# A change to a kernel

A Trainium2 kernel in raw Bass. Each change is traced through the code before it is run; then its result is given, and at the end why.

## The inputs

From the reference program:

~~~python
D_MODEL = 1024
BATCH = 1
SEQ = 256
DEPTH = 2
N_MEM = 256
EPS = 1e-6
NEG = -1e30
NSA_HEAD_DIM = 64
NSA_HEADS = (D_MODEL // 2) // NSA_HEAD_DIM
NSA_KV_GROUPS = 2
NSA_Q_WIDTH = NSA_HEADS * NSA_HEAD_DIM
NSA_KV_WIDTH = NSA_KV_GROUPS * NSA_HEAD_DIM
L_CMP = 32
D_CMP = 16
CMP_HIDDEN = 2 * NSA_HEAD_DIM
L_SLC = 64
N_SLC_SEL = 16
WINDOW = 512
Q_BLOCK = 128
FORCE_BONUS = 1.0e3
SGU_WIDTH = D_MODEL // 4
SGU_GROUPS = 4
SGU_CHUNK = 128
POOL_WIDTH = D_MODEL // 4
POOL_WINDOWS = (2, 4, 8, 16)
N_BRANCH = 3
IN_SPLITS = (NSA_Q_WIDTH, 6 * NSA_KV_WIDTH, 3 * NSA_HEADS, 2 * SGU_WIDTH, POOL_WIDTH, N_BRANCH * D_MODEL)
IN_WIDTH = NSA_Q_WIDTH + 6 * NSA_KV_WIDTH + 3 * NSA_HEADS + 2 * SGU_WIDTH + POOL_WIDTH + N_BRANCH * D_MODEL
XA_HEADS = 4
XA_HEAD_DIM = 128
XA_WIDTH = XA_HEADS * XA_HEAD_DIM
PEER_HEADS = 8
PEER_KEYS = 128
PEER_EXPERTS = PEER_KEYS * PEER_KEYS
PEER_QDIM = 128
PEER_TOPK = 16
PEER_BLOCK = 128
kernel_name = "hybrid_nsa_sgu_pool_peer_block"
~~~

The reference program's inputs, by name, type and shape:

~~~text
x: float32 [1, 256, 1024]
mem: float32 [1, 256, 1024]
mix_norm: float32 [2, 1024]
w_in: float32 [2, 1024, 5144]
nsa_q_norm: float32 [2, 64]
nsa_k_norm: float32 [2, 3, 64]
cmp_pe: float32 [2, 2, 32, 64]
cmp_w1: float32 [2, 2, 32, 64, 128]
cmp_w2: float32 [2, 2, 128, 64]
sgu_ln_g: float32 [2, 256]
sgu_ln_b: float32 [2, 256]
sgu_w: float32 [2, 4, 128, 128]
sgu_b: float32 [2, 4, 128]
pool_w: float32 [2, 4, 64, 64]
pool_scale: float32 [2, 256]
lift_a: float32 [2, 512, 1024]
lift_b: float32 [2, 256, 1024]
lift_c: float32 [2, 256, 1024]
w_out: float32 [2, 1024, 1024]
xa_norm: float32 [2, 1024]
mem_norm: float32 [2, 1024]
xa_wq: float32 [2, 1024, 512]
xa_wk: float32 [2, 1024, 512]
xa_wv: float32 [2, 1024, 512]
xa_q_norm: float32 [2, 128]
xa_k_norm: float32 [2, 128]
xa_wo: float32 [2, 512, 1024]
ffn_norm: float32 [2, 1024]
peer_wq: float32 [2, 1024, 1024]
peer_keys1: float32 [2, 128, 64]
peer_keys2: float32 [2, 128, 64]
peer_u: float32 [2, 16384, 1024]
peer_v: float32 [2, 16384, 1024]
~~~

## The kernel

This version passes the check below. Parts that the changes do not touch are left out, as marked.

~~~python
from contextlib import ExitStack
import numpy as np
import concourse.bass as bass
from concourse import mybir
F32 = mybir.dt.float32
F32R = mybir.dt.float32r
BF16 = mybir.dt.bfloat16
U32 = mybir.dt.uint32
ALU = mybir.AluOpType
ACT = mybir.ActivationFunctionType
AX = mybir.AxisListType
P = 128
DEPTH, D, S, MEM = 2, 1024, 256, 256
EPS, NEG = 1e-6, -1e30
HEADS, DK, KVG = 8, 64, 2
PAIRS = HEADS // 2
L_CMP, D_CMP, CMP_HID = 32, 16, 128
N_CMP = (S - L_CMP) // D_CMP + 1
NP_ = 16
SGU_W, SGU_G, POOL_W = 256, 4, 256
WINDOWS = (2, 4, 8, 16)
XH, XD = 4, 128
PH, KEYS, TOPK = 8, 128, 16
T = S // P
KD = D // P
COL = 512
LOWEST = -3.0e38
PER_CHUNK = 2
SLOTS = 4
RAW = 4
HELD = RAW * PER_CHUNK
BLOCKS = (["mem_k", "mem_v", "z_q", "z_kv0", "z_kv1", "z_sgu"] + [f"z_m{i}" for i in range(6)]
          + ["lift_b0", "lift_c0", "lift_a0", "lift_b1", "lift_c1", "lift_a1"]
          + ["out0", "out1", "xq", "xo0", "xo1", "pq0", "pq1"])
DEPTH_OF = {"lift_a": 4, "lift_b": 2, "lift_c": 2, "xo": 4}
ROWS = dict(mem_k=("mem", 0), mem_v=("mem", 0), lift_a=("br", 0), lift_b=("br", 4), lift_c=("br", 6), out=("mg", 0),
            xq=("xa", 0), xo=("xo", 0), pq=("fu", 0))
SECOND = ("mg", "fu")
def pieces_of(block):
    return DEPTH_OF.get(block.rstrip("01"), KD)
ORDER = [(b, k) for b in BLOCKS for k in range(pieces_of(b))]
_at = ORDER.index(("out0", 0))
ORDER[_at:_at + 2 * KD] = [(b, 4 * half + k) for half in range(2) for b in ("out0", "out1") for k in range(4)]
PROJ = len(ORDER)
U_PIECES = V_PIECES = KEYS * 2
PIECES = PROJ + U_PIECES + V_PIECES
CHUNKS = PIECES // PER_CHUNK
LAST = {b: ORDER.index((b, pieces_of(b) - 1)) + 1 for b in BLOCKS}
SHARED = PROJ + U_PIECES + V_PIECES // 2
PARITY = {b: i % 2 for i, b in enumerate(BLOCKS)}
assert PROJ % HELD == 0
USES = [(f"mem_T{i}", i) for i in range(4)] + [(f"mix_T{i}", i) for i in range(4)]
# ... lines 53 to 55 left out
UNITS = [(t, br, j) for t in range(T) for br in range(2) for j in range(PAIRS)]
# ... lines 57 to 67 left out
XUNITS = [(t, j) for t in range(T) for j in range(XH // 2)]
# ... lines 69 to 78 left out
USES += [(f"ps0_{i}", i) for i in range(4)] + [(f"ps1_{i}", i) for i in range(4)]
USES += [("slot_T0", 0), ("slot_T1", 1)]
G_TOK = 8
G_STEPS = S // G_TOK
HALF = KEYS // 2
LOAD_AT, NORM_AT, MEM_AT = HALF + 4, HALF + 12, (HALF + 20, HALF + 28, HALF + 36, HALF + 44)
PARTS = 3
EXP_AT, SLOTS_AT = 52, 56
assert 2 * G_STEPS == HALF
C_MIX, C_XA, C_FFN, C_MEM = 0, 8, 16, 24
C_QN, C_KN, C_XQN, C_XKN, C_PSC, C_SB, C_END = 32, 33, 36, 37, 38, 40, 44
K_ID, K_IO, K_CM, K_CN, K_C1, K_BM, K_I16 = 0, 128, 256, 512, 544, 576, 584
K_END = K_I16 + 16 + 1
OWN = [("memx", T * D), ("xn", T * D), ("mk", T * 512), ("mv", T * 512), ("mkT", XH * MEM), ("zkv", T * 768),
# ... lines 93 to 96 left out
REUSE = {"zq": ("memx", 0), "sg": ("memx", 1024), "rawd": ("mk", 0), "dT": ("mk", 0), "o": ("knd", 0),
# ... lines 98 to 100 left out
OFF = {}
# ... lines 102 to 105 left out
for _name, (_first, _in) in REUSE.items():
    OFF[_name] = OFF[_first] + _in
assert min(OFF["rout"], OFF["topi"]) >= KEYS * S // 2
BIG = KEYS * S
assert _o <= BIG, _o
class Signal:
    def __init__(self, sem, per, primed=0):
        self.sem, self.per, self.primed, self.sent = sem, per, primed, 0
    def value(self, layer, k):
        return layer * self.per + (k + self.primed)
def trunk(nc, x, mem, stream, cols, parb, parr, lnrow, zgw, consts, pm, tril, out):
    ctx = ExitStack()
    with ctx:
        def sb(name, shape, dt=F32):
            return ctx.enter_context(nc.sbuf_tensor(name, shape, dt))
        def sem(name):
            return ctx.enter_context(nc.semaphore(name))
        raw = sb("raw", [P, RAW, PER_CHUNK, COL])
        w_hi = sb("w_hi", [P, SLOTS, COL], F32R)
        w_lo = sb("w_lo", [P, SLOTS, COL], F32R)
        X = sb("X", [P, T, D])
        h_hi = sb("h_hi", [P, KD, S], F32R)
        h_lo = sb("h_lo", [P, KD, S], F32R)
        big = sb("big", [P, BIG])
        eg = sb("eg", [P, 2, 2, S], F32R)
        cst = sb("cst", [P, K_END])
        col = sb("col", [P, C_END])
        zg_hi = sb("zg_hi", [P, KD, 24], F32R)
        zg_lo = sb("zg_lo", [P, KD, 24], F32R)
        zeros = sb("zeros", [P, 128], BF16)
        iota_b = sb("iota_b", [P, P], BF16)
        hot_b = sb("hot_b", [P, G_TOK, KEYS], BF16)
        hot_w0 = sb("hot_w0", [P, G_TOK, PARTS, HALF], BF16)
        h2_lo = sb("h2_lo", [P, KD // 2, S], F32R)
        sel = sb("sel", [P, 5 * 256])
        topv, topf = sel[:, 0:256], sel[:, 256:512]
        cv = sel[:, 512:768].rearrange("p (t h k) -> p t h k", t=T, h=PH)
        ab = sel[:, 768:1280].rearrange("p (w t h k) -> p w t h k", w=2, t=T, h=PH)
        st = sb("st", [P, 96])
        tblw = cst[:, K_END - 1:K_END]
        def region(name, size, *dims):
            v = big[:, OFF[name]:OFF[name] + size]
            if not dims:
                return v
            names = "abcde"[:len(dims)]
            return v.rearrange(f"p ({' '.join(names)}) -> p {' '.join(names)}", **dict(zip(names[1:], dims[1:])))
        memx, xn, junk = (region(n, T * D, T, D) for n in ("memx", "xn", "junk"))
        mk, mv, zq, sg, ot, xo, tmp = (region(n, T * 512, T, 512) for n in ("mk", "mv", "zq", "sg", "o", "xo", "tmp"))
        mkT = region("mkT", XH * MEM, XH, MEM)
        zkv = region("zkv", T * 768, T, 6, 128)
        zp = region("zp", T * POOL_W, T, POOL_W)
        gates = region("gates", T * 3072, T, 3072)
        ng = region("ng", T * 24, T, 24)
        rawd = region("rawd", T * 512, T, 4, 2, DK)
# ... lines 160 to 188 left out
        kcd = cm[:, 320:448].rearrange("p (a d) -> p a d", a=2)
        KcB = cm[:, 448:512].rearrange("p (g h n) -> p g h n", g=2, h=2)
        sc = cm[:, 512:768].rearrange("p (t h n) -> p t h n", t=2, h=8)
        pcT = cm[:, 768:1024].rearrange("p (t s) -> p t s", t=2)
        h2_hi = eg[:, :, :, :].rearrange("p a b s -> p (a b) s")
        rout = region("rout", 2048)
        topi = region("topi", PH * 2 * 16).bitcast(U32)
        def rows_of(tag, kt):
            return (h2_hi, h2_lo) if tag in SECOND and kt < KD // 2 else (h_hi, h_lo)
        xqt, xqT = zq, region("qT", XH * S, XH, S)
        experts = big[:, :].rearrange("p (a t) -> p a t", t=S)
        ident = cst[:, K_ID:K_ID + P]
        iota = cst[:, K_IO:K_IO + P]
        cmask = cst[:, K_CM:K_CM + 256]
        cneg = cst[:, K_CN:K_CN + 32].rearrange("p (t n) -> p t n", t=2)
        cone = cst[:, K_C1:K_C1 + 32].rearrange("p (t n) -> p t n", t=2)
        bmask = cst[:, K_BM:K_BM + 8]
        iota16 = cst[:, K_I16:K_I16 + 16]
        rs = rout[:, :].rearrange("p (h f k) -> p h f k", h=PH, f=2)
        cand = rout[:, :].rearrange("p (h i j) -> p h i j", h=PH, i=TOPK)
        onehot = rout[:, :].rearrange("p (m j) -> p m j", j=TOPK)
        slots = topv.bitcast(BF16)
        slot_a, slot_b = slots[:, 0:S], slots[:, S:2 * S]
        slot_w = sel[:, 512:768]
        slot_parts = sel[:, 768:1280].bitcast(BF16)[:, 0:PARTS * S].rearrange("p (c t) -> p c t", c=PARTS)
        hot_a = topf.bitcast(BF16).rearrange("p (t a) -> p t a", t=G_TOK)
        hot_w = (hot_w0[:, :, :, :], sel[:, 512:1280].bitcast(BF16).rearrange("p (t c a) -> p t c a", t=G_TOK, c=PARTS))
        tv = topv[:, :].rearrange("p (h f k) -> p h f k", h=PH, f=2)
        ti = topi[:, :].rearrange("p (h f k) -> p h f k", h=PH, f=2)
        tf = topf[:, :].rearrange("p (h f k) -> p h f k", h=PH, f=2)
        iab = topv[:, :].rearrange("p (w m) -> p w m", w=2)
        ci = topi[:, 0:128]
        cia = topi[:, 128:256]
        ssm = st[:, 0:2]
        ssx = st[:, 2:4]
        ssh = st[:, 4:28]
        coef = st[:, 28:36]
        nmx = st[:, 36:40].rearrange("p (r h) -> p r h", r=2)
        bns = st[:, 40:52].rearrange("p (t s) -> p t s", t=2)
        mvr = st[:, 52:56].rearrange("p (t s) -> p t s", t=2)
        xsq = st[:, 90:94]
        ssk = st[:, 56:57]
        cmx = st[:, 58:74]
        sums = st[:, 74:90].rearrange("p (r h) -> p r h", r=2)
        acc = ctx.enter_context(nc.psum_tensor("acc", [P, 4, COL], F32))
        aux = ctx.enter_context(nc.psum_tensor("aux", [P, 4, COL], F32))
        upper = aux[:, 2:4, :].rearrange("p b c -> p (b c)")
        parts_ps = upper[:, 0:PARTS * S].rearrange("p (c t) -> p c t", c=PARTS)
        iota_ps = upper[:, PARTS * S:PARTS * S + P]
        chunk_in = [sem(f"chunk_in{r}") for r in range(RAW)]
        hi_ready = sem("hi_ready")
        lo_ready = sem("lo_ready")
        lo_shared = sem("lo_shared")
        used = sem("used")
        PER = dict(
            layer_free=2,
            mem_in=32, params=16 * 6,
            mem_n=1, mem_hi=4,
            x_sq=3, x_mean=3, x_sqrt=3, xn_ready=2,
            hi_T=26, yrows_ready=1,
            mk_mean=1, mk_sqrt=1, mk_n=1,
            zg_split=1, rawd_ready=1, qk_mean=1, qk_sqrt=1, knd_ready=1, qn_ready=1, blk_ready=1,
            hidrep=1, kc_mean=1, kc_sqrt=1, kcd_ready=1,
            sgw_ready=1, ln_mean=1, ln_sqrt=1, vn_ready=1, ob_ready=1,
            cs_ready=1, cs_exp=1, pc_ready=1,
            s_ready=len(UNITS), p_exp=len(UNITS), o_ready=1, merged_ready=2,
            xq_mean=1, xq_sqrt=1, xs_ready=len(XUNITS), xo_ready=1,
            cv_ready=1, w_exp=1, w_ready=1,
            u_out=KEYS, hot_a_made=2 * G_STEPS, hot_b_made=2 * G_STEPS, hot_w_made=2 * G_STEPS, g_full=2 * G_STEPS, g_out=2 * G_STEPS,
            eg_hi=KEYS, eg_ready=KEYS, v_out=1,
            acc_free0=sum(v == 0 for v in PARITY.values()), acc_free1=sum(v == 1 for v in PARITY.values()))
        PRIMED = dict(layer_free=2, u_out=4, g_out=2, acc_free0=1, acc_free1=1)
# ... lines 261 to 276 left out
        def bank(name):
            return aux[:, turn[name][0], :]
        class Engine:
            def __init__(self, eng, layer, own=None):
                self.e, self.layer, self.own, self.n, self.ahead = eng, layer, own, 0, 0
            def value(self, s, k):
                return s.value(self.layer, k + self.ahead * s.per)
            def wait(self, name, k=None):
                s = sig[name]
                self.e.wait_ge(s.sem, self.value(s, s.per if k is None else k))
            def wait_filled(self, use):
                b, j = turn[use]
                self.e.wait_ge(filled[b].sem, self.value(filled[b], j + 1))
            def wait_drained(self, use):
                b, j = turn[use]
                self.e.wait_ge(drained[b].sem, self.value(drained[b], j + 1))
            def wait_bank_free(self, use):
                b, j = turn[use]
                self.e.wait_ge(drained[b].sem, self.value(drained[b], j))
            def wait_block(self, block):
                i = BLOCKS.index(block)
                s = sig[f"acc_free{i % 2}"]
                self.e.wait_ge(s.sem, self.value(s, i // 2 + 1))
            def wait_pieces(self, n):
                self.e.wait_ge(used, self.layer * PIECES + (SLOTS + n))
            def settle(self):
                self.e.sem_inc(settled, 1)
            def step(self, ins, name=None, drains=None, block=None):
                if drains is not None:
                    b, j = turn[drains]
                    ins.then_inc(drained[b].sem, 1)
                    drained[b].sent += 1
                    self.wait_drained(drains)
                elif block is not None:
                    s = sig[f"acc_free{BLOCKS.index(block) % 2}"]
                    ins.then_inc(s.sem, 1)
                    s.sent += 1
                    self.wait_block(block)
                elif name is not None:
                    s = sig[name]
                    ins.then_inc(s.sem, 1)
                    s.sent += 1
                    self.e.wait_ge(s.sem, self.value(s, s.sent))
                else:
                    self.n += 1
                    ins.then_inc(self.own, 1)
                    self.e.wait_ge(self.own, self.n)
        def forget(count, *signals):
            for s in signals:
                s.sent -= count
        block = ctx.enter_context(nc.Block())
        @block.sync
        def _(sp):
            with sp.Fori(0, DEPTH * CHUNKS // RAW) as i:
                for r in range(RAW):
                    sp.wait_ge(lo_ready, i * (RAW * PER_CHUNK) + (r + 1) * PER_CHUNK)
                    sp.dma_start(raw[:, r], stream[bass.ds(i * RAW + r, 1)].rearrange(
                        "o p (k c) -> p (o k) c", c=COL)).then_inc(chunk_in[r], 16)
            sp.wait_ge(sig["layer_free"].sem, sig["layer_free"].value(DEPTH, 0))
            sp.dma_start(out.rearrange("(t p) d -> p t d", p=P), X[:]).then_inc(out_done, 16)
            sp.wait_ge(out_done, 16)
        @block.gpsimd
        def _(pool):
            pool.sem_inc(lo_ready, HELD)
            with pool.Fori(0, DEPTH) as layer:
                for first, end in ((0, SHARED), (SHARED, PIECES)):
                    with pool.Fori(0, (end - first) // HELD) as i:
                        for k in range(HELD):
# ... lines 345 to 351 left out
                            nc.gpsimd.tensor_tensor(w_lo[:, k % SLOTS, :], raw[:, k // PER_CHUNK, k % PER_CHUNK, :],
                                                    w_hi[:, k % SLOTS, :].bitcast(F32), ALU.subtract).then_inc(lo_ready, 1)
        @block.scalar
        def _(act):
            def load_memory(a, at):
                act.dma_start(memx, mem.rearrange("(t p) d -> p t d", p=P)).then_inc(sig["mem_in"].sem, 16)
                act.dma_start(col[:], cols[at].rearrange("o p c -> p (o c)")).then_inc(sig["mem_in"].sem, 16)
            def memory_hi(a, i):
                a.wait_filled(f"mem_T{i}")
                src = bank(f"mem_T{i}").rearrange("p (k t) -> p k t", t=S)
                for k in range(2):
                    kt = 2 * i + k
                    a.step(nc.scalar.activation(h_hi[:, kt, :], src[:, k, :], ACT.Copy,
                                                scale=col[:, C_MEM + kt:C_MEM + kt + 1]), "mem_hi" if k else None)
# ... lines 366 to 378 left out
            with act.Fori(0, DEPTH) as layer:
                a = Engine(act, layer, act_step)
                done = [0]
                PER_TURN = RAW * PER_CHUNK
                TURNS = CHUNKS // RAW * 16
                def hi_piece(k, turn_value, free_value):
                    act.wait_ge(chunk_in[(k // PER_CHUNK) % RAW], turn_value)
                    act.wait_ge(used, free_value)
                    nc.scalar.activation(w_hi[:, k % SLOTS, :], raw[:, (k // PER_CHUNK) % RAW, k % PER_CHUNK, :],
                                         ACT.Copy).then_inc(hi_ready, 1)
                def hi(n):
                    for _ in range(n):
                        k = done[0]
                        hi_piece(k, layer * TURNS + (k // PER_TURN + 1) * 16, layer * PIECES + (k + 1))
                        done[0] += 1
                        for m in range(5):
                            if done[0] == LAST[f"z_m{m}"] + SLOTS:
                                read_gates(m)
                def read_gates(m):
                    b = f"z_m{m}"
                    a.wait_pieces(LAST[b])
                    for t in range(T):
                        a.step(nc.scalar.activation(gates[:, t, m * COL:(m + 1) * COL], acc[:, PARITY[b] * 2 + t, :],
                                                    ACT.Tanh, scale=0.5), block=b if t == T - 1 else None)
                def hi_T(name, k0, nk, gain=1.0):
                    a.wait_filled(name)
                    src = bank(name).rearrange("p (k t) -> p k t", t=S)
                    for k in range(nk):
                        scale = gain if isinstance(gain, float) else col[:, gain + k:gain + k + 1]
                        a.step(nc.scalar.activation(rows_of(name[:2], k0)[0][:, k0 + k, :], src[:, k, :], ACT.Copy,
                                                    scale=scale), "hi_T" if k == nk - 1 else None)
                def half_squares(n):
                    for t in range(T):
                        a.step(nc.scalar.activation(junk[:, t, 0:COL], X[:, t, n * COL:(n + 1) * COL], ACT.Square,
                                                    accum_out=xsq[:, 2 * n + t:2 * n + t + 1]),
                               "x_sq" if n and t else None)
                def root(v, mean, done_name, k=1):
                    a.wait(mean, k)
                    a.step(nc.scalar.activation(v, v, ACT.Sqrt), done_name)
                hi(SLOTS)
                a.wait("layer_free", 0)
                for name, size, src in (("w1", 4256, parb), ("sgw", 1280, parr), ("zgw", 192, zgw)):
                    act.dma_start(big[:, OFF[name]:OFF[name] + size],
                                  src[bass.ds(layer, 1)].rearrange("o p c -> p (o c)")).then_inc(sig["params"].sem, 16)
                act.dma_start(lnr, lnrow[bass.ds(layer, 1)].broadcast_to((P, 512))).then_inc(sig["params"].sem, 16)
                act.dma_start(trl, tril).then_inc(sig["params"].sem, 16)
                act.dma_start(big[:, OFF["pm"]:OFF["pm"] + 1536], pm).then_inc(sig["params"].sem, 16)
# ... lines 426 to 512 left out
                def key_rows(i, key):
                    at = slice(key, key + 1) if isinstance(i, int) else bass.ds(i * 4 + key, 1)
                    return experts[:, at, :].rearrange("p o t -> p (o t)")
                def key_out(i, key):
                    act.wait_ge(used, layer * PIECES + i * 8 + (PROJ + SLOTS + 2 * (key + 1)))
                    nc.scalar.activation(key_rows(i, key), acc[:, key % 4, 0:S],
                                         ACT.Gelu_apprx_tanh).then_inc(sig["u_out"].sem, 1)
# ... lines 520 to 539 left out
                def key_hi(i, key):
                    act.wait_ge(used, layer * PIECES + i * 8 + (SLOTS + PROJ + U_PIECES + 2 * (key - 1)))
                    nc.scalar.activation(eg[:, key % 2, 0, :], key_rows(i, key), ACT.Copy).then_inc(sig["eg_hi"].sem, 1)
# ... lines 543 to 546 left out
                for end in (HALF, LOAD_AT) + tuple(k + 2 for k in MEM_AT) + (KEYS,):
# ... lines 548 to 566 left out
                    if end == LOAD_AT:
                        a.wait("eg_ready", HALF)
                        a.settle()
                        load_memory(a, bass.ds(layer + 1, 1))
# ... lines 571 to 579 left out
        def _(pe_):
            pe_.sem_inc(used, SLOTS)
            pe_.wait_ge(const_in, 16)
            def memory_T(e, i):
                e.wait("mem_n")
                e.wait_bank_free(f"mem_T{i}")
                for c in range(4):
                    k, t = 2 * i + c // 2, c % 2
                    ins = pe_.transpose(bank(f"mem_T{i}")[:, c * P:(c + 1) * P], memx[:, t, k * P:(k + 1) * P], ident)
                b, _ = turn[f"mem_T{i}"]
                ins.then_inc(filled[b].sem, 1)
                filled[b].sent += 1
# ... lines 592 to 595 left out
            with pe_.Fori(0, DEPTH) as layer:
# ... lines 597 to 599 left out
                def fill(ins, use):
                    b, _ = turn[use]
                    ins.then_inc(filled[b].sem, 1)
                    filled[b].sent += 1
                def transposes(use, sources, waited=False):
                    if not waited:
                        e.wait_bank_free(use)
                    at = 0
                    for src in sources:
                        rows = src.shape[0]
                        ins = pe_.transpose(bank(use)[:, at:at + rows], src, ident[0:rows, 0:rows])
                        at += rows
                    fill(ins, use)
                def rows_T(uses, src, k0=0):
                    for i, use in enumerate(uses):
                        transposes(use, [src[:, t, k * P:(k + 1) * P] for k in (k0 + 2 * i, k0 + 2 * i + 1)
                                         for t in range(T)])
                piece_block = [(b, k, pieces_of(b)) for b, k in ORDER]
                def rows_there(tag, kt):
                    if (tag, kt // 2) not in waited:
                        waited.add((tag, kt // 2))
                        if (tag, kt) == ("br", 6):
                            e.wait("yrows_ready")
                        else:
                            e.wait_drained(f"{tag}_T{kt // 2}")
# ... lines 625 to 736 left out
                def scores(u):
                    t, br, j = UNITS[u]
                    w = P * (t + 1)
                    e.wait_bank_free(f"s{u}")
                    fill(pe_.matmul(bank(f"s{u}")[:, 0:2 * w], qT[:, j, t * P:(t + 1) * P], kTm[:, br, j // 2, :, 0:w],
                                    start=True, stop=True), f"s{u}")
# ... lines 743 to 789 left out
                def xscores(u):
                    t, j = XUNITS[u]
                    e.wait_bank_free(f"xs{u}")
                    for h in range(2):
                        ins = pe_.matmul(bank(f"xs{u}")[:, h * MEM:(h + 1) * MEM], xqT[:, 2 * j + h, t * P:(t + 1) * P],
                                         mkT[:, 2 * j + h, :], start=True, stop=True)
                    fill(ins, f"xs{u}")
# ... lines 797 to 832 left out
                for t in range(T):
                    for i in range(4):
# ... lines 835 to 839 left out
                        fill(ins, use)
                def weights_step(i, s, half):
                    pe_.wait_ge(sig["g_out"].sem, layer * (2 * G_STEPS) + i * 2 + (half * G_STEPS + s + 1))
                    pe_.wait_ge(sig["hot_b_made"].sem, layer * (2 * G_STEPS) + i * 2 + (half * G_STEPS + s + 1))
                    pe_.wait_ge(sig["hot_w_made"].sem, layer * (2 * G_STEPS) + i * 2 + (half * G_STEPS + s + 1))
                    into = aux[:, s, :].rearrange("p (t a) -> p t a", t=G_TOK)
                    for r in range(G_TOK):
                        for c in range(PARTS):
                            ins = pe_.matmul(into[:, r, :], hot_b[:, r, :], hot_w[s][:, r, c, :],
                                             start=(r == 0 and c == 0), stop=(c == PARTS - 1), skip_group_check=True)
                    ins.then_inc(sig["g_full"].sem, 1)
# ... lines 851 to 853 left out
                for k0, k1 in ((0, SLOTS_AT), (SLOTS_AT, HALF), (HALF, KEYS)):
# ... lines 855 to 863 left out
                    with pe_.Fori(0, (k1 - k0) // 4) as i:
                        for r in range(8):
                            q, kh = r // 2, r % 2
                            if kh == 0:
                                if k0 == HALF and q % 2 == 0:
                                    weights_step(i, q // 2, 0)
                                pe_.wait_ge(sig["u_out"].sem, layer * KEYS + i * 4 + (k0 + q + 1))
                            pe_.wait_ge(lo_ready, layer * PIECES + i * 8 + (HELD + PROJ + 2 * k0 + r + 1))
                            for k in range(4):
# ... lines 873 to 879 left out
                pe_.wait_ge(zero_set, 1)
                pe_.wait_ge(sig["u_out"].sem, layer * KEYS + (KEYS + 4))
                for q in range(4):
                    pe_.matmul(acc[:, q, :], zeros[:], zeros[:, 0:1].broadcast_to((P, COL)), start=True, stop=False)
                for k0, k1 in zip((0, HALF) + MEM_AT, (HALF,) + MEM_AT + (KEYS,)):
# ... lines 885 to 888 left out
                    with pe_.Fori(0, (k1 - k0) // 4) as i:
                        for r in range(8):
                            q, dh = r // 2, r % 2
                            if dh == 0:
                                if k0 == 0 and q % 2 == 0:
                                    weights_step(i, q // 2, 1)
                                pe_.wait_ge(sig["eg_ready"].sem, layer * KEYS + i * 4 + (k0 + q + 1))
                            pe_.wait_ge(lo_ready, layer * PIECES + i * 8 + (HELD + PROJ + U_PIECES + 2 * k0 + r + 1))
                            slot = r % SLOTS
# ... lines 898 to 908 left out
        def _(dve):
            V = nc.vector
            V.memset(zeros[:], 0.0).then_inc(zero_set, 1)
            dve.wait_ge(const_in, 16)
            V.tensor_copy(iota_b[:], iota).then_inc(zero_set, 1)
            dve.wait_ge(zero_set, 2)
            for n, v in PRIMED.items():
# ... lines 916 to 920 left out
            def memory_rows(d):
                d.wait("mem_in")
                for t in range(T):
                    d.step(V.tensor_scalar(memx[:, t, :], memx[:, t, :], ssm[:, t:t + 1], None, ALU.mult),
                           "mem_n" if t else None)
            def memory_lo(d, i):
                d.wait("mem_hi", i + 1)
                src = bank(f"mem_T{i}").rearrange("p (k t) -> p k t", t=S)
                for k in range(2):
                    kt = 2 * i + k
                    ins = V.scalar_tensor_tensor(out=h_lo[:, kt, :], in0=src[:, k, :], scalar=col[:, C_MEM + kt:C_MEM + kt + 1],
                                                 in1=h_hi[:, kt, :].bitcast(F32), op0=ALU.mult, op1=ALU.subtract)
                    if k:
                        d.step(ins, drains=f"mem_T{i}")
                    else:
                        d.step(ins)
# ... lines 937 to 948 left out
            with dve.Fori(0, DEPTH) as layer:
                d = Engine(dve, layer, dve_step)
                hiT = [0]
                def stt(o, i0, s, i1, op0, op1):
                    return V.scalar_tensor_tensor(out=o, in0=i0, scalar=s, in1=i1, op0=op0, op1=op1)
# ... lines 954 to 969 left out
                def mean(v, n, name):
                    d.step(V.tensor_scalar(v, v, 1.0 / n, EPS, ALU.mult, ALU.add), name)
                def rows_norm(v, src, dst, name):
                    for t in range(T):
                        d.step(V.tensor_scalar(dst[:, t, :], src[:, t, :], v[:, t:t + 1], None, ALU.mult),
                               name if t == T - 1 else None)
                def read_block(b, dsts, scale=None):
                    d.wait_pieces(LAST[b])
                    n = len(dsts)
                    for i, (t, c0, c1, dst) in enumerate(dsts):
                        src = acc[:, PARITY[b] * 2 + t, c0:c1]
                        ins = V.tensor_copy(dst, src) if scale is None else \
                            V.tensor_scalar(dst, src, scale[:, t:t + 1], None, ALU.mult)
                        d.step(ins, block=b if i == n - 1 else None)
# ... lines 984 to 1136 left out
                for t in range(T):
                    ins = stt(sc[:, t], bank("cmp_s")[:, t * P:(t + 1) * P].rearrange("p (h n) -> p h n", h=8), DK ** -0.5,
                              cneg[:, t, :].unsqueeze(1).broadcast_to((P, 8, 16)), ALU.mult, ALU.add)
                    if t:
                        d.step(ins, drains="cmp_s")
                    else:
                        d.step(ins)
                scf = sc.rearrange("p t h n -> p (t h) n")
                cmb = cmx.unsqueeze(2).broadcast_to((P, 16, 16))
                d.step(V.tensor_reduce(cmx, scf, AX.X, ALU.max))
                d.step(V.tensor_tensor(scf, scf, cmb, ALU.subtract), "cs_ready")
                def unit_scores(u):
                    t, br, j = UNITS[u]
                    w = P * (t + 1)
                    use = f"s{u}"
                    mask = (cmask[:, P:2 * P] if t == 0 else cmask).unsqueeze(1).broadcast_to((P, 2, w))
                    d.wait_filled(use)
                    d.step(stt(sring[:, u % 2, :, 0:w], bank(use)[:, 0:2 * w].rearrange("p (h s) -> p h s", h=2), DK ** -0.5,
                               mask, ALU.mult, ALU.add), drains=use)
                    d.step(V.tensor_reduce(nmx[:, u % 2, :], sring[:, u % 2, :, 0:w], AX.X, ALU.max, negate=True), "s_ready")
                def combine(use, t, k, weights, first, done=None):
                    d.step(V.reciprocal(coef, weights))
                    d.step(stt(coef, ng[:, t, k:24:3], 1.0, coef, ALU.add, ALU.mult))
                    d.wait_filled(use)
                    dst = (ot if first else tmp)[:, t, :].rearrange("p (h c) -> p h c", h=8)
                    d.step(V.tensor_tensor(dst, bank(use).rearrange("p (h c) -> p h c", h=8),
                                           coef.unsqueeze(2).broadcast_to((P, 8, DK)), ALU.mult), drains=use)
                    if not first:
                        d.step(V.tensor_tensor(ot[:, t, :], ot[:, t, :], tmp[:, t, :], ALU.add), done)
                unit_scores(0)
                unit_scores(1)
                d.wait("cs_exp")
                d.step(V.tensor_tensor(sc, sc, cone.unsqueeze(2).broadcast_to((P, 2, 8, 16)), ALU.mult))
                d.step(V.tensor_reduce(cmx, scf, AX.X, ALU.add))
                d.step(V.tensor_scalar(cmx, cmx, 1e-30, None, ALU.max), "pc_ready")
# ... lines 1172 to 1192 left out
                def gate(branch, n, first):
                    b = f"lift_{'abc'[branch]}{n}"
                    d.wait_pieces(LAST[b])
                    gs = slice(branch * D + n * COL, branch * D + (n + 1) * COL)
                    cs = slice(n * COL, (n + 1) * COL)
                    for t in range(T):
                        dst = merged[:, t, cs] if first else tmp[:, t, :]
                        d.step(stt(dst, gates[:, t, gs], 1.0, acc[:, PARITY[b] * 2 + t, :], ALU.add, ALU.mult),
                               block=b if t else None)
                    if not first:
                        d.step(V.tensor_tensor(merged[:, :, cs], merged[:, :, cs], tmp, ALU.add),
                               "merged_ready" if branch == 0 else None)
# ... lines 1205 to 1216 left out
                def add_block(b, n):
                    d.wait_pieces(LAST[b])
                    for t in range(T):
                        v = X[:, t, n * COL:(n + 1) * COL]
                        d.step(V.tensor_tensor(v, v, acc[:, PARITY[b] * 2 + t, :], ALU.add), block=b if t else None)
                def add_rows(block, tag, gain, k):
                    for n in range(2):
                        add_block(f"{block}{n}", n)
                        for i in (2 * n, 2 * n + 1):
                            lo_T(f"{tag}_T{i}", 2 * i, 2, gain + 2 * i)
                    d.wait("x_sq", k)
                    d.step(V.tensor_tensor(ssx, xsq[:, 0:2], xsq[:, 2:4], ALU.add))
                    mean(ssx, D, "x_mean")
                    d.wait("x_sqrt", k)
                    d.step(V.reciprocal(ssx, ssx))
# ... lines 1232 to 1246 left out
                def x_scores(u):
                    t, j = XUNITS[u]
                    d.wait_filled(f"xs{u}")
                    m = nmx[:, u % 2, :]
                    d.step(V.tensor_reduce(m, bank(f"xs{u}").rearrange("p (h m) -> p h m", h=2), AX.X, ALU.max, negate=True))
                    d.step(V.tensor_tensor(m, m, ssh[:, 4 * t + 2 * j:4 * t + 2 * j + 2], ALU.mult), "xs_ready")
                x_scores(0)
                x_scores(1)
                for u, (t, j) in enumerate(XUNITS):
# ... lines 1256 to 1260 left out
                    if j == 1:
# ... lines 1262 to 1264 left out
                        d.step(V.tensor_tensor(xo[:, t, :].rearrange("p (h c) -> p h c", h=4),
                                               bank(f"xo_{t}").rearrange("p (h c) -> p h c", h=4),
                                               coef[:, 0:4].unsqueeze(2).broadcast_to((P, 4, XD)), ALU.mult),
                               drains=f"xo_{t}")
                sig["xo_ready"].sent += 1
# ... lines 1270 to 1282 left out
                for t in range(T):
# ... lines 1284 to 1298 left out
                    for h in range(PH):
                        d.step(V.tensor_tensor(cand[:, h], tv[:, h, 0, :].unsqueeze(2).broadcast_to((P, 16, 16)),
                                               tv[:, h, 1, :].unsqueeze(1).broadcast_to((P, 16, 16)), ALU.add))
                    for h in range(PH):
                        v = cand[:, h].rearrange("p i j -> p (i j)")
# ... lines 1304 to 1307 left out
                        d.step(V.match_replace(v, w[:, 0:8], v, LOWEST))
                        d.step(V.max(w[:, 8:16], v))
                        d.step(V.max_index(c[:, 8:16], w[:, 8:16], v))
                    d.step(V.tensor_scalar(cia, ci, 4, None, ALU.logical_shift_right))
                    d.step(V.tensor_copy(iab[:, 0, :], cia))
                    d.step(V.tensor_scalar(cia, ci, 15, None, ALU.bitwise_and))
                    d.step(V.tensor_copy(iab[:, 1, :], cia))
                    for f in range(2):
                        d.step(V.tensor_tensor(onehot, iab[:, f, :].unsqueeze(2).broadcast_to((P, 128, 16)),
                                               iota16.unsqueeze(1).broadcast_to((P, 128, 16)), ALU.is_equal))
                        oh = onehot.rearrange("p (h k) j -> p h k j", h=PH)
                        d.step(V.tensor_tensor(oh, oh, tf[:, :, f, :].unsqueeze(2).broadcast_to((P, PH, 16, 16)), ALU.mult))
                        d.step(V.tensor_reduce(ab[:, f, t].rearrange("p h k -> p (h k)"), onehot, AX.X, ALU.add))
                cvf = cv[:, :, :, :].rearrange("p t h k -> p (t h) k")
                d.step(V.tensor_reduce(cmx, cvf, AX.X, ALU.max))
                d.step(V.tensor_tensor(cvf, cvf, cmb, ALU.subtract), "cv_ready")
                d.wait("w_exp")
                d.step(V.tensor_reduce(cmx, cvf, AX.X, ALU.add))
                d.step(V.reciprocal(cmx, cmx))
                d.step(V.tensor_tensor(cvf, cvf, cmb, ALU.mult), "w_ready")
                d.wait_filled("slot_T0")
                d.step(V.tensor_copy(slots, bank("slot_T0")), drains="slot_T0")
                d.wait_filled("slot_T1")
                d.step(V.tensor_copy(slot_w, bank("slot_T1")[:, 0:S]), drains="slot_T1")
                for c in range(PARTS):
                    d.step(V.tensor_copy(slot_parts[:, c, :], slot_w))
                    if c < PARTS - 1:
                        d.step(V.tensor_tensor(slot_w, slot_w, slot_parts[:, c, :], ALU.subtract))
                d.step(V.tensor_copy(parts_ps, slot_parts))
                d.step(V.tensor_copy(iota_ps, iota_b[:]))
                def tokens(v, i, s):
                    return v[:, bass.ds(i * (2 * G_TOK) + s * G_TOK, G_TOK)]
                def hot_rows(i, s, half):
                    if not isinstance(i, int) or half or s or i:
                        dve.wait_ge(sig["g_full"].sem, layer * (2 * G_STEPS) + i * 2 + (half * G_STEPS + s))
                    V.tensor_tensor(hot_b[:, :, :], iota_ps.unsqueeze(1).broadcast_to((P, G_TOK, KEYS)),
                                    tokens(slot_b, i, s).unsqueeze(2).broadcast_to((P, G_TOK, KEYS)),
                                    ALU.is_equal).then_inc(sig["hot_b_made"].sem, 1)
                def hot_weights(i, s, half):
                    if not isinstance(i, int) or half or s or i:
                        dve.wait_ge(sig["hot_w_made"].sem, layer * (2 * G_STEPS) + i * 2 + (half * G_STEPS + s))
                    V.tensor_tensor(hot_a, iota_ps[:, half * HALF:(half + 1) * HALF].unsqueeze(1).broadcast_to((P, G_TOK, HALF)),
                                    tokens(slot_a, i, s).unsqueeze(2).broadcast_to((P, G_TOK, HALF)),
                                    ALU.is_equal).then_inc(sig["hot_a_made"].sem, 1)
                    dve.wait_ge(sig["hot_a_made"].sem, layer * (2 * G_STEPS) + i * 2 + (half * G_STEPS + s + 1))
                    at = bass.ds(i * (2 * G_TOK) + s * G_TOK, G_TOK)
                    V.tensor_tensor(hot_w[s % 2], hot_a.unsqueeze(2).broadcast_to((P, G_TOK, PARTS, HALF)),
                                    parts_ps[:, :, at].rearrange("p c t -> p t c").unsqueeze(3).broadcast_to(
                                        (P, G_TOK, PARTS, HALF)),
                                    ALU.mult).then_inc(sig["hot_w_made"].sem, 1)
                def weigh(i, s, half):
                    v = experts[:, half * HALF:(half + 1) * HALF, bass.ds(i * (2 * G_TOK) + s * G_TOK, G_TOK)]
                    V.tensor_tensor(v, v, aux[:, s % 2, :].rearrange("p (t a) -> p a t", t=G_TOK),
                                    ALU.mult).then_inc(sig["g_out"].sem, 1)
                def weighted(i, q):
                    src = experts[:, bass.ds(i * 4 + q, 1), :].rearrange("p o t -> p (o t)")
                    dve.wait_ge(sig["eg_hi"].sem, layer * KEYS + i * 4 + (q + 1))
                    V.tensor_tensor(eg[:, q % 2, 1, :], src, eg[:, q % 2, 0, :].bitcast(F32),
                                    ALU.subtract).then_inc(sig["eg_ready"].sem, 1)
                hot_rows(0, 0, 0)
                hot_weights(0, 0, 0)
                hot_weights(0, 1, 0)
                d.wait("u_out", HALF)
                d.settle()
                with dve.Fori(0, G_STEPS // 2 - 1) as i:
                    for q in range(2):
                        hot_rows(i, q + 1, 0)
                        weigh(i, q, 0)
                        hot_weights(i, q + 2, 0)
                last = G_STEPS // 2 - 1
# ... lines 1378 to 1384 left out
                weighted(0, 0)
                d.wait("u_out", KEYS)
                d.settle()
                with dve.Fori(0, G_STEPS // 2 - 1) as i:
# ... lines 1389 to 1406 left out
                lo_at = tuple(k + 4 for k in MEM_AT)
                for k0, k1 in zip((HALF, NORM_AT) + lo_at, (NORM_AT,) + lo_at + (KEYS,)):
                    d.ahead = 1
                    if k0 == NORM_AT:
# ... lines 1411 to 1415 left out
                    with dve.Fori(k0 // 4, k1 // 4) as i:
# ... lines 1417 to 1420 left out
                        V.tensor_tensor(w_lo[:, SLOTS - 1, :], raw[:, RAW - 1, PER_CHUNK - 1, :],
                                        w_hi[:, SLOTS - 1, :].bitcast(F32), ALU.subtract).then_inc(lo_shared, 1)
                d.wait("eg_ready")
                d.wait("v_out")
# ... lines 1425 to 1434 left out
def constants():
# ... lines 1436 to 1449 left out
    for g, w in enumerate(WINDOWS):
# ... lines 1451 to 1454 left out
        pm[0, g], pm[1, g], pm[2, g] = m[:P, :P], m[P:, P:], m[:P, P:]
    return c, tril, np.ascontiguousarray(pm.transpose(2, 0, 1, 3)).reshape(P, -1)
def layouts(inp):
    def proj(w, n):
        return w[:, n * COL:(n + 1) * COL].reshape(-1, P, COL)
    stream = np.empty((DEPTH, PIECES, P, COL), np.float32)
    for l in range(DEPTH):
# ... lines 1462 to 1473 left out
        stream[l, :PROJ] = np.stack([blocks[b][k] for b, k in ORDER])
        u = inp["peer_u"][l].reshape(KEYS, KEYS, 2, 4, P).transpose(0, 2, 4, 3, 1)
        stream[l, PROJ:PROJ + U_PIECES] = u.reshape(U_PIECES, P, COL)
        v = inp["peer_v"][l].reshape(KEYS, KEYS, 2, COL).transpose(0, 2, 1, 3)
        stream[l, PROJ + U_PIECES:] = v.reshape(V_PIECES, P, COL)
    stream = stream.reshape(DEPTH * CHUNKS, PER_CHUNK, P, COL).transpose(0, 2, 1, 3).reshape(DEPTH * CHUNKS, P, -1)
# ... lines 1480 to 1482 left out
    cols[:DEPTH, :, C_QN] = np.tile(inp["nsa_q_norm"], (1, 2))
    cols[:DEPTH, :, C_KN:C_KN + 3] = np.tile(inp["nsa_k_norm"], (1, 1, 2)).transpose(0, 2, 1)
# ... lines 1485 to 1493 left out
    for g in range(4):
        pw[:, :DK, g, g % 2, :] = inp["pool_w"][:, g]
    keys = np.zeros((DEPTH, 2, DK, 2, KEYS), np.float32)
    keys[:, 0, :, 0], keys[:, 1, :, 1] = (inp[k].transpose(0, 2, 1) for k in ("peer_keys1", "peer_keys2"))
    parr = np.concatenate([sgw, pw.reshape(DEPTH, P, -1), keys.reshape(DEPTH, P, -1)], 2)
# ... lines 1499 to 1501 left out
    arrays = dict(x=inp["x"][0], mem=inp["mem"][0], stream=stream, cols=cols, parb=parb, parr=parr, lnrow=lnrow,
                  zgw=zgw, consts=consts, pm=pm, tril=tril)
    return {k: np.ascontiguousarray(v) for k, v in arrays.items()}
_INS = ["x", "mem", "stream", "cols", "parb", "parr", "lnrow", "zgw", "consts", "pm", "tril"]
def kernel(**inputs):
    import concourse.bacc as _bacc
    from concourse.bass_utils import run_bass_kernel_spmd as _run
    arrays = layouts({k: np.asarray(v) for k, v in inputs.items()})
    nc = _bacc.Bacc("TRN2", target_bir_lowering=False, num_devices=1)
    aps = {k: nc.dram_tensor(k + "_dram", arrays[k].shape, mybir.dt.float32, kind="ExternalInput").ap() for k in _INS}
    out = nc.dram_tensor("out_dram", (S, D), mybir.dt.float32, kind="ExternalOutput").ap()
    trunk(nc, out=out, **aps)
    r = _run(nc, [{k + "_dram": arrays[k] for k in _INS}], core_ids=[0])
    return r.results[0]["out_dram"].reshape(1, S, D)
~~~

## The check

Each version is built for the chip and then run in the instruction-level simulator with its race detector on. The run must end, and the outputs must be finite and agree with the reference within bounds. A version can fail by a data race, a semaphore race, a deadlock, NaN or inf, wrong values, a read of memory that it has not written, or a refusal by the build. The simulator fills memory that was never written with NaN and refuses most reads of bytes that still belong to an earlier tile. The race detector takes semaphore waits and drains, with what follows from them, as order. Queue order serves between TensorE's matmuls and transposes, except in the row-tile case below; on another engine it does not order a compute instruction's write after an earlier compute instruction's read, whatever the distance. It also counts as data races, when nothing orders them, two engines on one PSUM bank and 32-partition quadrant, reads included; two matmuls from different row tiles of one tiling mode into one bank and quadrant; and two Pool instructions in which different Q7 cores both read or both write the same 16 partitions, the cores being counted from each operand's start partition. A wait on an engine's compute instruction covers its earlier compute instructions. Most reads of SBUF or PSUM bytes last written under another tensor's name are refused, padding included.

## Change 1, to the kernel above

~~~diff
--- before.py
+++ after.py
@@ -207,10 +207,10 @@
         rs = rout[:, :].rearrange("p (h f k) -> p h f k", h=PH, f=2)
         cand = rout[:, :].rearrange("p (h i j) -> p h i j", h=PH, i=TOPK)
         onehot = rout[:, :].rearrange("p (m j) -> p m j", j=TOPK)
-        slots = topv.bitcast(BF16)
-        slot_a, slot_b = slots[:, 0:S], slots[:, S:2 * S]
+        slot_stage = hot_b[:, 0:4, :].rearrange("p t a -> p (t a)").rearrange("p (t n) -> p t n", n=2)
+        slot_b = topv.bitcast(BF16).rearrange("p (t n) -> p t n", n=2)
         slot_w = sel[:, 512:768]
-        slot_parts = sel[:, 768:1280].bitcast(BF16)[:, 0:PARTS * S].rearrange("p (c t) -> p c t", c=PARTS)
+        slot_parts = hot_w0.rearrange("p t c a -> p (t c a)").rearrange("p (t c n) -> p t c n", c=PARTS, n=2)
         hot_a = topf.bitcast(BF16).rearrange("p (t a) -> p t a", t=G_TOK)
         hot_w = (hot_w0[:, :, :, :], sel[:, 512:1280].bitcast(BF16).rearrange("p (t c a) -> p t c a", t=G_TOK, c=PARTS))
         tv = topv[:, :].rearrange("p (h f k) -> p h f k", h=PH, f=2)
@@ -233,8 +233,9 @@
         acc = ctx.enter_context(nc.psum_tensor("acc", [P, 4, COL], F32))
         aux = ctx.enter_context(nc.psum_tensor("aux", [P, 4, COL], F32))
         upper = aux[:, 2:4, :].rearrange("p b c -> p (b c)")
-        parts_ps = upper[:, 0:PARTS * S].rearrange("p (c t) -> p c t", c=PARTS)
-        iota_ps = upper[:, PARTS * S:PARTS * S + P]
+        parts_words, rest_words = upper[:, 0:PARTS * S].bitcast(U32), upper[:, PARTS * S:PARTS * S + S].bitcast(U32)
+        parts_ps = upper[:, 0:PARTS * S].bitcast(BF16).rearrange("p (t c n) -> p t c n", c=PARTS, n=2)
+        rest_ps = upper[:, PARTS * S:PARTS * S + S].bitcast(BF16).rearrange("p (a n) -> p a n", n=2)
         chunk_in = [sem(f"chunk_in{r}") for r in range(RAW)]
         hi_ready = sem("hi_ready")
         lo_ready = sem("lo_ready")
@@ -1326,34 +1327,44 @@
                 d.step(V.reciprocal(cmx, cmx))
                 d.step(V.tensor_tensor(cvf, cvf, cmb, ALU.mult), "w_ready")
                 d.wait_filled("slot_T0")
-                d.step(V.tensor_copy(slots, bank("slot_T0")), drains="slot_T0")
+                slot_cols = bank("slot_T0").rearrange("p (w t) -> p w t", w=2).unsqueeze(3).broadcast_to((P, 2, S, 2))
+                d.step(V.tensor_copy(slot_stage, slot_cols[:, 0]))
+                d.step(V.tensor_copy(slot_b, slot_cols[:, 1]), drains="slot_T0")
                 d.wait_filled("slot_T1")
                 d.step(V.tensor_copy(slot_w, bank("slot_T1")[:, 0:S]), drains="slot_T1")
                 for c in range(PARTS):
-                    d.step(V.tensor_copy(slot_parts[:, c, :], slot_w))
+                    d.step(V.tensor_copy(slot_parts[:, :, c, :], slot_w.unsqueeze(2).broadcast_to((P, S, 2))))
                     if c < PARTS - 1:
-                        d.step(V.tensor_tensor(slot_w, slot_w, slot_parts[:, c, :], ALU.subtract))
-                d.step(V.tensor_copy(parts_ps, slot_parts))
-                d.step(V.tensor_copy(iota_ps, iota_b[:]))
+                        d.step(V.tensor_tensor(slot_w, slot_w, slot_parts[:, :, c, 0], ALU.subtract))
+                d.step(V.tensor_scalar(parts_words, slot_parts.rearrange("p t c n -> p (t c n)").bitcast(U32), 0, None,
+                                       ALU.bitwise_or))
+                d.step(V.tensor_scalar(rest_words, hot_b[:, 0:4, :].rearrange("p t a -> p (t a)").bitcast(U32), 0, None,
+                                       ALU.bitwise_or))
                 def tokens(v, i, s):
-                    return v[:, bass.ds(i * (2 * G_TOK) + s * G_TOK, G_TOK)]
+                    return v[:, bass.ds(i * (2 * G_TOK) + s * G_TOK, G_TOK), :]
+                iota_pairs = iota_b.rearrange("p (a n) -> p a n", n=2)
                 def hot_rows(i, s, half):
                     if not isinstance(i, int) or half or s or i:
                         dve.wait_ge(sig["g_full"].sem, layer * (2 * G_STEPS) + i * 2 + (half * G_STEPS + s))
-                    V.tensor_tensor(hot_b[:, :, :], iota_ps.unsqueeze(1).broadcast_to((P, G_TOK, KEYS)),
-                                    tokens(slot_b, i, s).unsqueeze(2).broadcast_to((P, G_TOK, KEYS)),
+                    V.tensor_tensor(hot_b.rearrange("p t (a n) -> p t a n", n=2),
+                                    iota_pairs.unsqueeze(1).broadcast_to((P, G_TOK, KEYS // 2, 2)),
+                                    tokens(slot_b, i, s).unsqueeze(2).broadcast_to((P, G_TOK, KEYS // 2, 2)),
                                     ALU.is_equal).then_inc(sig["hot_b_made"].sem, 1)
                 def hot_weights(i, s, half):
                     if not isinstance(i, int) or half or s or i:
                         dve.wait_ge(sig["hot_w_made"].sem, layer * (2 * G_STEPS) + i * 2 + (half * G_STEPS + s))
-                    V.tensor_tensor(hot_a, iota_ps[:, half * HALF:(half + 1) * HALF].unsqueeze(1).broadcast_to((P, G_TOK, HALF)),
-                                    tokens(slot_a, i, s).unsqueeze(2).broadcast_to((P, G_TOK, HALF)),
+                    V.tensor_tensor(hot_a.rearrange("p t (a n) -> p t a n", n=2),
+                                    iota_pairs[:, half * HALF // 2:(half + 1) * HALF // 2, :].unsqueeze(1).broadcast_to(
+                                        (P, G_TOK, HALF // 2, 2)),
+                                    tokens(rest_ps, i, s).unsqueeze(2).broadcast_to((P, G_TOK, HALF // 2, 2)),
                                     ALU.is_equal).then_inc(sig["hot_a_made"].sem, 1)
                     dve.wait_ge(sig["hot_a_made"].sem, layer * (2 * G_STEPS) + i * 2 + (half * G_STEPS + s + 1))
                     at = bass.ds(i * (2 * G_TOK) + s * G_TOK, G_TOK)
-                    V.tensor_tensor(hot_w[s % 2], hot_a.unsqueeze(2).broadcast_to((P, G_TOK, PARTS, HALF)),
-                                    parts_ps[:, :, at].rearrange("p c t -> p t c").unsqueeze(3).broadcast_to(
-                                        (P, G_TOK, PARTS, HALF)),
+                    V.tensor_tensor(hot_w[s % 2].rearrange("p t c (a n) -> p t c a n", n=2),
+                                    hot_a.rearrange("p t (a n) -> p t a n", n=2).unsqueeze(2).broadcast_to(
+                                        (P, G_TOK, PARTS, HALF // 2, 2)),
+                                    parts_ps[:, at, :, :].unsqueeze(3).broadcast_to(
+                                        (P, G_TOK, PARTS, HALF // 2, 2)),
                                     ALU.mult).then_inc(sig["hot_w_made"].sem, 1)
                 def weigh(i, s, half):
                     v = experts[:, half * HALF:(half + 1) * HALF, bass.ds(i * (2 * G_TOK) + s * G_TOK, G_TOK)]
~~~

### Trace

1. Hunks in order.
 - Views: `slots`/`slot_a` go. `slot_stage` lies on `hot_b[:, 0:4, :]`, `slot_b` takes all of `topv` as bf16 pairs, and `slot_parts` moves from `sel[:, 768:1280]` to `hot_w0`.
 - PSUM views of `upper` (aux banks 2 and 3): `parts_words`/`parts_ps` on words 0–767, `rest_words`/`rest_ps` on words 768–1023; `iota_ps` goes.
 - Fill: slot values are copied out doubled, parts are made doubled, and two U32 `bitwise_or` copies write PSUM.
 - `tokens` gains a pair axis; `hot_rows` takes iota from `iota_b` in SBUF.
 - `hot_weights` reads `rest_ps` and `parts_ps`, with a pair axis on every operand.
 - No wait or increment inside `hot_rows` or `hot_weights` changes; the fill gains one plain `d.step`.

2. Sizes of the views. `hot_b[:, 0:4, :]` holds 4*128 = 512 bf16, which is (256, 2). `topv` is 256 fp32 words, so 512 bf16, again (256, 2). `hot_w0` holds 8*3*64 = 1536 bf16, which is 256*3*2. In PSUM, 768 words give 1536 bf16 and 256 words give 512. The end is 768 + 256 = 1024 words, exactly the two banks of `upper`. All the shapes close.

3. Does staging overwrite live bytes? `hot_b` and `hot_w0` are separate tensors, and in the printed lines their only other users are the hot builders and `weights_step`. In layer 0 nothing has used them yet. In layer 1 the risk is TensorE still reading them from layer 0. `hot_rows` waits for `g_full` before reusing `hot_b`, and `g_full` rises on the last matmul of a step. The final step's `weigh` lies in cut lines, but its input is the product of those matmuls, and DVE closes the layer behind `d.wait("v_out")`. TensorE issues the V matmuls after the second-half weights and completes matmuls in program order, so the old reads are finished.

4. Does `slot_b` in `topv` clobber a live value? `topv` last held `iab`, consumed by `d.step` instructions that wait for themselves. The older `slots` occupied the same 512 bf16. `hot_a` lies on `topf`, which is disjoint.

5. Order within the fill. `slot_cols` is bank `slot_T0` viewed as (2, 256) with a zero-step pair axis. Column group 0 was the old `slot_a` and group 1 the old `slot_b`. The first copy is a plain `d.step`; the second carries `drains="slot_T0"`, so the bank is released only after both reads. The added step advances `self.n` and `dve_step` together. The reset behind `settle` is partly in left-out lines, but this pair stays equal for any number of steps.

6. Parts, by hand. c=0: `slot_parts[:, :, 0, :]` gets bf16(w) twice per token, then `slot_w` loses column n=0 at a stride of six elements. c=1 repeats this; c=2 ends without a subtraction. Each step waits, so the read after write is ordered. The arithmetic is the old three-part split. All 1536 elements are written before the U32 read, and all 512 of `slot_stage` before `rest_words`. No NaN-filled byte is read.

7. Are the PSUM writes legal? The Trainium skill's PSUM page says VectorE writes of narrower elements replace whole words, so a bf16 write would be the hazard. Here both outputs are U32, a 4-byte dtype. The op is `bitwise_or` with 0; the skill's page on DVE scalar operands says bit-vector mode passes raw bits exactly, so no fp32 conversion damages the pairs. The code already uses U32 `bitwise_and` with integer immediates. A 768-word run crosses from bank 2 into bank 3, which the former parts copy of 768 fp32 words also did.

8. The PSUM reads are bf16 at even element offsets. Reads of any dtype at element alignment are allowed. `rest_ps[t]` is the doubled slot_a of token t; `parts_ps[t, c]` is part c doubled. One operand per instruction comes from PSUM: `iota_pairs` is SBUF against `rest_ps`, and `hot_a` is SBUF against `parts_ps`. `hot_rows` has two SBUF inputs, both starting at partition 0, so no quadrant mismatch arises. `iota_b` was written at the start and waited on through `zero_set` reaching 2.

9. Index trips.
 - Trip i=0, s=0, half=0: tokens 0–7; iota pairs 0–31, values 0–63.
 - Middle trip i=7, s=1: tokens 7*16+8 = 120–127.
 - Last, i=15, s=1, half=1: tokens 248–255; `half * HALF // 2` = 32, so pairs 32–63, values 64–127.
 Flattened (a, n) order equals the old a order, so `hot_b`, `hot_a` and `hot_w` hold their former contents.

10. Do staging bytes get overwritten too early by the hot builders? `hot_rows(0, 0, 0)` writes `hot_b` with no `g_full` wait, but the `rest_words` read is a waited step. `hot_weights(0, 0, 0)` writes `hot_w0` after the waited `parts_words` read. `hot_weights(0, 1, 0)` writes `sel[:, 512:1280]`, over `slot_w` and `ab`. The last `slot_w` read is a waited step, and the transposes of `ab` and `cv` finished before `wait_filled` of `slot_T0` and `slot_T1`.

11. Bank conflicts? `weights_step` writes aux banks 0 and 1 while VectorE reads 2 and 3. Bank 3 was already read in that span, so words 896–1023 add no new bank. `mem_T2` and `mem_T3` use banks 2 and 3 only from the last two of `MEM_AT`, HALF+36 and HALF+44 of the V pass, after TensorE has passed both sets of weight steps; the builders' reads precede the `hot_w_made` increments those steps waited for.

12. Does the multiply have too many dimensions? Its shape is (P, 8, 3, 32, 2): four free dims, where the skill names the tensor-tensor layout `s3s3d3_tt` with three 3-D patterns. Steps per operand follow. Output: 192, 64, 2, 1, fully contiguous, so one dim. `hot_a`: 64, 0, 2, 1, where the last two merge, leaving three. `parts_ps`: 6, 2, 0, 1, where 6 = 3*2 merges t with c, leaving 24 by 32 by 2, three dims. Each operand fits three free dims once contiguous neighbours merge, with 1536 elements on all three. The new (t c n) order is what makes the third merge work; the old (c t) order would not have merged. Whether the builder merges each operand by itself is not printed. The comparisons have (8, 64, 2) and (8, 32, 2), three free dims unmerged.

13. Weighing. Values, first writes, write-after-read order and bank use all close. The riskiest new access is the multiply reading `parts_ps[:, at, :, :].unsqueeze(3)`, closed by the step pattern 6, 2, 0, 1 that reduces to three dims. A build refusal there is the remaining doubt; the forecast is a pass.

Verdict before the run: it passes the check (chance of passing: 77 in 100).

### Result

The version passed the check. It also gave the right result on a Trainium2 chip.

## Why change 1 passed

A near version was refused by the build:

~~~text
AssertionError: ran out of SBUF while allocating tensor st (dt.float32[128, 96]); need 384B, have 288B (base=229056, top=229344)
  line 1523, in kernel: trunk(nc, out=out, **aps)
  line 145, in trunk: st = sb("st", [P, 96])
  line 120, in sb: return ctx.enter_context(nc.sbuf_tensor(name, shape, dt))
~~~

From that version to this one (the hunks that bear on the fault; one other is left out):

~~~diff
--- before.py
+++ after.py
@@ -136,5 +136,4 @@
         iota_b = sb("iota_b", [P, P], BF16)
         hot_b = sb("hot_b", [P, G_TOK, KEYS], BF16)
-        slot_a = sb("slot_a", [P, S, 2], BF16)
         hot_w0 = sb("hot_w0", [P, G_TOK, PARTS, HALF], BF16)
         h2_lo = sb("h2_lo", [P, KD // 2, S], F32R)
@@ -209,7 +208,8 @@
         cand = rout[:, :].rearrange("p (h i j) -> p h i j", h=PH, i=TOPK)
         onehot = rout[:, :].rearrange("p (m j) -> p m j", j=TOPK)
+        slot_stage = hot_b[:, 0:4, :].rearrange("p t a -> p (t a)").rearrange("p (t n) -> p t n", n=2)
         slot_b = topv.bitcast(BF16).rearrange("p (t n) -> p t n", n=2)
         slot_w = sel[:, 512:768]
-        slot_parts = hot_w0.rearrange("p t c a -> p (t c a)").rearrange("p (c t n) -> p c t n", c=PARTS, n=2)
+        slot_parts = hot_w0.rearrange("p t c a -> p (t c a)").rearrange("p (t c n) -> p t c n", c=PARTS, n=2)
         hot_a = topf.bitcast(BF16).rearrange("p (t a) -> p t a", t=G_TOK)
         hot_w = (hot_w0[:, :, :, :], sel[:, 512:1280].bitcast(BF16).rearrange("p (t c a) -> p t c a", t=G_TOK, c=PARTS))
@@ -234,7 +234,7 @@
         aux = ctx.enter_context(nc.psum_tensor("aux", [P, 4, COL], F32))
         upper = aux[:, 2:4, :].rearrange("p b c -> p (b c)")
-        parts_words, iota_words = upper[:, 0:PARTS * S].bitcast(U32), upper[:, PARTS * S:PARTS * S + P // 2].bitcast(U32)
-        parts_ps = upper[:, 0:PARTS * S].bitcast(BF16).rearrange("p (c t n) -> p c t n", c=PARTS, n=2)
-        iota_ps = upper[:, PARTS * S:PARTS * S + P // 2].bitcast(BF16).rearrange("p (a n) -> p a n", n=2)
+        parts_words, rest_words = upper[:, 0:PARTS * S].bitcast(U32), upper[:, PARTS * S:PARTS * S + S].bitcast(U32)
+        parts_ps = upper[:, 0:PARTS * S].bitcast(BF16).rearrange("p (t c n) -> p t c n", c=PARTS, n=2)
+        rest_ps = upper[:, PARTS * S:PARTS * S + S].bitcast(BF16).rearrange("p (a n) -> p a n", n=2)
         chunk_in = [sem(f"chunk_in{r}") for r in range(RAW)]
         hi_ready = sem("hi_ready")
@@ -1329,15 +1329,16 @@
                 d.wait_filled("slot_T0")
                 slot_cols = bank("slot_T0").rearrange("p (w t) -> p w t", w=2).unsqueeze(3).broadcast_to((P, 2, S, 2))
-                d.step(V.tensor_copy(slot_a[:, :, :], slot_cols[:, 0]))
+                d.step(V.tensor_copy(slot_stage, slot_cols[:, 0]))
                 d.step(V.tensor_copy(slot_b, slot_cols[:, 1]), drains="slot_T0")
                 d.wait_filled("slot_T1")
                 d.step(V.tensor_copy(slot_w, bank("slot_T1")[:, 0:S]), drains="slot_T1")
                 for c in range(PARTS):
-                    d.step(V.tensor_copy(slot_parts[:, c, :, :], slot_w.unsqueeze(2).broadcast_to((P, S, 2))))
+                    d.step(V.tensor_copy(slot_parts[:, :, c, :], slot_w.unsqueeze(2).broadcast_to((P, S, 2))))
                     if c < PARTS - 1:
-                        d.step(V.tensor_tensor(slot_w, slot_w, slot_parts[:, c, :, 0], ALU.subtract))
-                d.step(V.tensor_scalar(parts_words, slot_parts.rearrange("p c t n -> p (c t n)").bitcast(U32), 0, None,
+                        d.step(V.tensor_tensor(slot_w, slot_w, slot_parts[:, :, c, 0], ALU.subtract))
+                d.step(V.tensor_scalar(parts_words, slot_parts.rearrange("p t c n -> p (t c n)").bitcast(U32), 0, None,
                                        ALU.bitwise_or))
-                d.step(V.tensor_scalar(iota_words, iota_b[:, :].bitcast(U32), 0, None, ALU.bitwise_or))
+                d.step(V.tensor_scalar(rest_words, hot_b[:, 0:4, :].rearrange("p t a -> p (t a)").bitcast(U32), 0, None,
+                                       ALU.bitwise_or))
                 def tokens(v, i, s):
                     return v[:, bass.ds(i * (2 * G_TOK) + s * G_TOK, G_TOK), :]
@@ -1356,5 +1357,5 @@
                                     iota_pairs[:, half * HALF // 2:(half + 1) * HALF // 2, :].unsqueeze(1).broadcast_to(
                                         (P, G_TOK, HALF // 2, 2)),
-                                    tokens(slot_a, i, s).unsqueeze(2).broadcast_to((P, G_TOK, HALF // 2, 2)),
+                                    tokens(rest_ps, i, s).unsqueeze(2).broadcast_to((P, G_TOK, HALF // 2, 2)),
                                     ALU.is_equal).then_inc(sig["hot_a_made"].sem, 1)
                     dve.wait_ge(sig["hot_a_made"].sem, layer * (2 * G_STEPS) + i * 2 + (half * G_STEPS + s + 1))
~~~

The SBUF budget is where it could most easily have broken: slot_a needs a pair-duplicated home of 256 * 2 bf16, or 1024 bytes per partition.

The near version bought it with `slot_a = sb("slot_a", [P, S, 2], BF16)`. The build stopped at the last printed allocation, `st = sb("st", [P, 96])`: "need 384B, have 288B", 96 bytes short. The allocator's message states the rule: a tensor must fit between its base and top 229344.

The passing version allocates nothing new. `slot_stage` borrows `hot_b[:, 0:4, :]`, exactly 512 bf16, until the second `bitwise_or` copies it to `rest_words` in PSUM. That copy is a waited `d.step` ahead of `hot_rows(0, 0, 0)`, which overwrites `hot_b`. By this arithmetic the `st` base falls to 228032, its end is 228416, and 928 bytes stay free.

The PSUM home is legal because the write is U32; the PSUM page requires 4-byte VectorE writes and allows bf16 reads at element alignment. `iota_b` now serves from SBUF, leaving words 768–1023 for slot_a.

The near version never built, so its (c t n) parts order was not run.

The trace in hindsight. The forecast was right, but no step added up SBUF or named the allocation limit; step 2's views and step 10's order come closest, showing that existing tensors hold the staging and are reused only after waited copies.

Step 3 is false: "TensorE issues the V matmuls after the second-half weights". `weights_step(i, q // 2, 1)` stands inside the V pass, for `k0 == 0`, interleaved with keys 0 to 63; later V matmuls do follow it, so its conclusion survives.

Steps 3, 10 and 11 lean on left-out lines for the last `weigh`, the slot transposes and the `memory_T` calls. Step 12's doubt about merging dims is settled by the build and the correct chip run.

To carry over. When a change duplicates operands into pairs, count whether each widened copy gets new SBUF or borrows an existing tensor, and check that the last read of the borrowed bytes (for `slot_stage`, a waited copy) is known complete before their next writer.
